# A change to a kernel

A Trainium2 kernel in Tile. Each change is traced through the code before it is run; then its result is given, and at the end why.

## The inputs

From the reference program:

~~~python
D_MODEL = 1024
BATCH = 1
SEQ = 256
DEPTH = 2
GRID_W = 64
CTX_LEN = 256
N_EVEN = (DEPTH + 1) // 2
N_ODD = DEPTH // 2
N_MOD = 9
D_FF = 2816
NORM_EPS = 1e-6
MIX_WIDTH = D_MODEL
A_WIDTH = MIX_WIDTH // 2
A_HEADS = 4
A_QK_DIM = A_WIDTH // (2 * A_HEADS)
A_V_DIM = 2 * A_QK_DIM
B_WIDTH = MIX_WIDTH - A_WIDTH
AB_IN = 3 * A_WIDTH + 3 * B_WIDTH
HY_IN = 3 * B_WIDTH
HY_ORDER = 2
HY_SHORT = 3
HY_EMB = 33
HY_BANDS = (HY_EMB - 1) // 2
HY_FILTER_HID = 64
HY_INNER = 2
HY_FILTER_STD = 0.03
HY_TARGET = 1e-2
HY_MAX_DECAY = math.log(HY_TARGET) / 0.3
HY_MIN_DECAY = math.log(HY_TARGET) / 1.5
C_WIDTH = MIX_WIDTH
C_HEADS = 16
C_HEAD_DIM = C_WIDTH // C_HEADS
NA_ROWS_MAX = 8
NA_COLS = 16
ROPE_BASE = 10000.0
QBLOCK = 128
kernel_name = 'hybrid_diffattn_hyena_natten_macaron_dit'
~~~

The reference program's inputs, by name, type and shape:

~~~text
x: float32 [1, 256, 1024]
c: float32 [1, 1024]
ctx: float32 [1, 256, 1024]
c_ctx: float32 [1024]
mod_w: float32 [2, 1024, 9216]
mod_b: float32 [2, 9216]
norm_w: float32 [2, 3, 1024]
ffn_w1: float32 [2, 2, 1024, 2816]
ffn_w3: float32 [2, 2, 1024, 2816]
ffn_w2: float32 [2, 2, 2816, 1024]
ab_w_in: float32 [1, 1024, 3072]
ab_w_out: float32 [1, 1024, 1024]
diff_lambda: float32 [1, 4, 64]
diff_subln_w: float32 [1, 128]
hy_conv_w: float32 [1, 3, 1536]
hy_conv_b: float32 [1, 1536]
hy_f_w0: float32 [1, 33, 64]
hy_f_b0: float32 [1, 64]
hy_f_w1: float32 [1, 2, 64, 64]
hy_f_b1: float32 [1, 2, 64]
hy_f_freq: float32 [1, 64]
hy_f_wout: float32 [1, 64, 2048]
hy_bias: float32 [1, 2, 512]
na_w_in: float32 [1, 1024, 3072]
na_w_out: float32 [1, 1024, 1024]
na_rpb: float32 [1, 16, 15, 31]
final_norm_w: float32 [1024]
~~~

## The kernel

This version passes the check below. Parts that the changes do not touch are left out, as marked.

~~~python
import math
from contextlib import ExitStack
import numpy as np
import concourse.bass as bass
import concourse.tile as tile
from concourse import mybir
from concourse._compat import with_exitstack
F32 = mybir.dt.float32
F32R = mybir.dt.float32r
AF = mybir.ActivationFunctionType
ALU = mybir.AluOpType
AX = mybir.AxisListType
PSUM = bass.MemoryType.PSUM
DRAM = bass.MemoryType.DRAM
P = 128
D = 1024
NDC = D // P
LAT = 256
TOK = 512
DFF = 2816
FB = 256
NFB = DFF // FB
EPS = 1e-6
LAM_INIT = 0.8 - 0.6 * math.exp(-0.3 * 0)
MAGIC = 1.5 * 2.0**23
TWO_PI = 2.0 * math.pi
PI_LO = 3.1415925
C1 = 6.28125
C2 = float(np.float32(math.floor((TWO_PI - C1) * 2.0**20) / 2.0**20))
C3 = TWO_PI - C1 - C2
NEG = -1.0e30
# ... lines 32 to 38 stand in the diff
KEPT_W = CST_W + NDC * TOK + 920
def constants():
    f32 = np.float32
    cst = np.zeros((P, CST_W), f32)
    cst[:, _CO["ident"]] = np.eye(P)
# ... lines 44 to 52 stand in the diff
    ok = (k[None] >= start[:, None]) & (k[None] < start[:, None] + 16)
    cst[:, _CO["mask"]] = np.tile(np.where(ok, 0.0, NEG), (2, 1))
    n = LAT
    t = np.linspace(0.0, 1.0, n, dtype=f32)
    w = f32(2.0 * math.pi / n) * np.arange(n, dtype=f32)
    bands = np.linspace(1e-4, 15, 16, dtype=f32)
    ang = (bands[:, None] * w[None]).astype(f32).astype(np.float64)
    tmp[:33] = np.concatenate([t[None].astype(np.float64), np.cos(ang), -np.sin(ang)])
    inv = (f32(10000.0) ** (-np.arange(16, dtype=f32) / f32(16))).astype(f32)
    tt = np.arange(n)
    pos = np.stack([tt // 64, tt % 64]).astype(f32)
    d = np.arange(P) % 64
    a = (pos[d // 32] * inv[d % 16][:, None]).astype(f32).astype(np.float64)
# ... lines 66 to 83 stand in the diff
    def tile(self, shape, dt, **kw):
        size = 4 * math.prod(shape[1:])
        if size >= 1024:
            kw["align_bytes"] = min(size & -size, 2048)
        return self.pool.tile(shape, dt, **kw)
@with_exitstack
def tile_dit(ctx: ExitStack, tc: tile.TileContext, a: dict, out: bass.AP, dbg=None):
# ... lines 91 to 103 stand in the diff
    pd = ctx.enter_context(tc.tile_pool(name="pd", bufs=2, space=PSUM))
    ps_ = ctx.enter_context(tc.tile_pool(name="ps", bufs=2, space=PSUM))
    dr = ctx.enter_context(tc.tile_pool(name="dr", bufs=1, space=DRAM))
    def pair(pool, tag, dt, name):
        t = pool.tile([P, 2, TOK], dt, tag=tag, name=name)
        return t[:, 0], t[:, 1]
    def H(dt=F32R, name="h"):
        return pair(hp, "h", dt, name)
    def G(dt=F32R, name="g"):
        return pair(gp, "g", dt, name)
    def M(dt=F32R, name="m"):
        return pair(mp, "m", dt, name)
    def T(dt=F32, w=TOK, name="t"):
        return tp.tile([P, w], dt, tag="t", name=name)
    def X(name="x"):
        return xp.tile([P, LAT], F32, tag="x", name=name)
    def PU():
        return pu.tile([P, TOK], F32, tag="u", name="pu")
    def PD():
        return pd.tile([P, TOK], F32, tag="d", name="pd")
    def PS():
        return ps_.tile([P, TOK], F32, tag="s", name="ps")
    V = nc.vector
    S = nc.scalar
    def split(hi, lo, src, eng=V):
        S.activation(hi, src, AF.Copy)
        eng.tensor_tensor(lo, src, hi.bitcast(F32), op=ALU.subtract)
    def mm3(ps, wh, wl, xh, xl, start, stop):
        nc.tensor.matmul(ps, wh, xh, start=start, stop=False)
        nc.tensor.matmul(ps, wh, xl, start=False, stop=False)
        nc.tensor.matmul(ps, wl, xh, start=False, stop=stop)
    kept = const.tile([P, KEPT_W], F32, name="kept")
    used = [0]
    def keep(w):
        used[0] += w
        return kept[:, used[0] - w : used[0]]
    cst = keep(CST_W)
    nc.sync.dma_start(cst, a["cst"])
# ... lines 142 to 148 stand in the diff
    V.memset(nhalf, -0.5)
    w0 = T(name="w0")
    nc.sync.dma_start(w0[:33, :64], a["hy_f_w0"][0])
    nc.sync.dma_start(w0[:33, 192:448], a["tmp"][:33])
    nc.sync.dma_start(w0[:64, 64:192].rearrange("p (i f) -> p i f", i=2), a["hy_f_w1"][0].rearrange("i p f -> p i f"))
# ... lines 154 to 162 stand in the diff
    V.tensor_copy(fcol, pst[:, 16:20])
    sF = keep(NDC * 38).rearrange("p (k f) -> p k f", k=NDC)
    V.memset(sF, 0.0)
    S.activation(sF[:, :, 6:8], pst[:, :16].rearrange("p (s k) -> p k s", s=2), AF.Silu)
    prow = T(name="prow")
    V.memset(prow[:, :128], 0.0)
    ROWS = {}
    r = 0
    for nm, src, n in (
        ("nw", a["norm_w"].rearrange("l i (k p) -> (l i k) p", p=P), 48),
        ("fw", a["final_norm_w"].rearrange("(k p) -> k p", p=P), 8),
        ("cw", a["hy_conv_w"].rearrange("o j (k p) -> (o j k) p", p=P), 36),
# ... lines 175 to 181 stand in the diff
    pst = PS()
    nc.tensor.transpose(pst[:, :P], prow[:, :P], ident)
    V.tensor_copy(pcol, pst[:, :P])
    def col(nm, i=0, n=1):
        return pcol[:, ROWS[nm] + i : ROWS[nm] + i + n]
    modb = keep(144).rearrange("p (l f) -> p l f", l=2)
    for l in range(2):
        mrow = T(name="mrow")
        nc.gpsimd.dma_start(mrow[:72, :P], a["mod_b"][l].rearrange("(k p) -> k p", p=P))
        pst = PS()
        nc.tensor.transpose(pst[:, :72], mrow[:72, :P], ident[:72, :72])
        V.tensor_copy(modb[:, l], pst[:, :72])
    res = [keep(TOK) for d in range(NDC)]
    modT = [keep(144).rearrange("p (k s) -> p k s", s=2) for l in range(2)]
    def raw():
        return wp.tile([P, 8, 256], F32, tag="raw", bufs=3, name="raw")
    def mod_rows(l, i, k, n, f):
        return a["mod_w"][l][P * k : P * k + P * n, D * i + f[0] : D * i + f[1]]
    def mod_finish(l, batch, sums):
        for b, i in enumerate(batch):
            V.tensor_tensor(
                modT[l][:, 8 * i : 8 * i + 8].rearrange("p (h q) s -> p h q s", h=2),
                sums(b),
                modb[:, l, 8 * i : 8 * i + 8].rearrange("p (h q) -> p h q", h=2).unsqueeze(3).to_broadcast([P, 2, 4, 2]),
# ... lines 206 to 231 stand in the diff
                                 tile_position=(0, 32 * j))
        if not last:
            return
        part = sp.tile([P, 512], F32, tag="part", bufs=1, name="part")
        S.activation(part, ps, AF.Copy)
        ps2 = PS()
        n = 4 * len(batch)
        for q in range(4):
            nc.tensor.matmul(ps2[:, n * q : n * q + n], part[:, P * q : P * q + P], sel[:, :n], start=True, stop=True)
        mod_finish(l, batch, lambda b: ps2[:, : 4 * n].rearrange("p (q b h s) -> p b h q s", q=4, h=2, s=2)[:, b])
    def mod_row(l, batch, i, k):
        mw = gp.tile([P, 2, 512], F32, tag="g", name="mw")
        nc.sync.dma_start(mw, mod_rows(l, i, k, 1, (0, D)).rearrange("p (h f) -> p h f", h=2))
# ... lines 245 to 256 left out
        ps = mod_acc["ps"]
# ... lines 258 to 269 left out
    for l, bs in ((0, ((4, 3, 5), (7, 6, 8))), (1, ((1, 0, 2), (4, 3, 5), (7, 6, 8)))):
        mod_queue += [x for b in bs for i in b for x in [(mod_row, l, b, i, k) for k in range(NDC)] + [(mod_sum, l, b, i)]]
    for x in range(len(mod_queue) - 3, -1, -1):
        if mod_queue[x][0] == mod_sum:
            mod_queue.insert(x + 2, mod_queue.pop(x))
    def mod_some(n):
        for _ in range(n):
            if mod_queue:
                f, *x = mod_queue.pop(0)
                f(*x)
    def mod_until(l, i):
        n = [x for x, m in enumerate(mod_queue) if m[1] == l and m[3] == i]
        if n:
# ... lines 283 to 317 stand in the diff
        for i in range(3):
            ps = PD()
            if i == 0:
                nc.tensor.matmul(ps[:64, :256], w0[:33, :64], w0[:33, 192:448], start=True, stop=True)
            else:
                nc.tensor.matmul(ps[:64, :256], w0[:64, 64 * i : 64 * i + 64], hid, start=True, stop=True)
            x = T(name="fx")[:64, :LAT]
            V.tensor_scalar(x, ps[:64, :256], fcol[:64, i : i + 1], freq, op0=ALU.add, op1=ALU.mult)
            n = T(name="fn")[:64, :LAT]
            V.tensor_scalar(n, x, 1.0 / TWO_PI, MAGIC, op0=ALU.mult, op1=ALU.add)
            V.tensor_scalar(n, n, MAGIC, None, op0=ALU.subtract)
            for cc in (C1, C2, C3):
                V.scalar_tensor_tensor(x, n, -cc, x, op0=ALU.mult, op1=ALU.add)
            V.tensor_scalar(x, x, PI_LO, -PI_LO, op0=ALU.min, op1=ALU.max)
            if i < 2:
                hid = T(name="hid")[:64, :LAT]
                S.activation(hid, x, AF.Sin)
        hid = T(name="hid")
        for q in range(2):
            S.activation(hid[:64, LAT * q : LAT * q + LAT], x, AF.Sin)
            S.activation(hid[64:, LAT * q : LAT * q + LAT], x, AF.Sin, scale=1.0 - 2 * q)
            V.memset(hid[64:, LAT * q : LAT * q + 1], 0.0)
        return hid
    taps = {}
    def filter_taps(o, psum, hid, wo, win, skip, tab):
        aa, bb = taps[o] = [], []
# ... lines 344 to 381 stand in the diff
        for d in range(NDC):
            q = acc if d == 0 else X("sq")
            S.activation(q, res[d][:, sl], AF.Square)
            if 0 < d < NDC - 1:
                V.tensor_tensor(acc, acc, q, op=ALU.add)
        st = PS()
        for t in range(2):
            ts_ = slice(P * t, P * t + P)
            nc.tensor.matmul(st[:, t : t + 1], acc[:, ts_], ones, start=True, stop=False)
            nc.tensor.matmul(st[:, t : t + 1], q[:, ts_], ones, start=False, stop=True)
        rs = sp.tile([P, 2], F32, tag="rs", name="rs")
        V.tensor_scalar(rs, st[:, :2], 1.0 / D, EPS, op0=ALU.mult, op1=ALU.add)
        nc.gpsimd.tensor_tensor(rs, rs, nhalf[:, :2], op=ALU.pow)
        return rs
    def token_rstd(s):
        rs = token_rs(s)
# ... lines 398 to 400 left out
        bs = sp.tile([P, LAT], F32, tag="bs", name="bs")
        S.activation(bs, bc[:, :LAT], AF.Copy)
        return bs
    class Adaln:
        def __init__(self, l, k):
            self.l, self.k, self.h, self.bs = l, k, [], {}
        def stats(self, s):
            self.bs[s] = token_rstd(s)
        def stream(self, s):
            l, k = self.l, self.k
            if s not in self.bs:
                self.stats(s)
            bs = self.bs[s]
            sl = slice(LAT * s, LAT * s + LAT)
            A = sp.tile([P, 8], F32, tag="A", name="A")
            V.scalar_tensor_tensor(A, modT[l][:, (3 * k + 1) * 8 : (3 * k + 2) * 8, s], 1.0,
                                   col("nw", (3 * l + k) * 8, 8), op0=ALU.add, op1=ALU.mult)
            for d in range(NDC):
                if len(self.h) == d:
                    self.h.append(H(name="h"))
                hi, lo = self.h[d]
                B = modT[l][:, 3 * k * 8 + d, s : s + 1]
                x = X("xr")
                V.scalar_tensor_tensor(x, res[d][:, sl], A[:, d : d + 1], bs, op0=ALU.mult, op1=ALU.mult)
                S.activation(hi[:, sl], x, AF.Identity, bias=B)
                V.scalar_tensor_tensor(lo[:, sl], x, B, hi[:, sl].bitcast(F32), op0=ALU.add, op1=ALU.subtract)
    def whalf(src, name, shape=(8, P), eng=V):
        hi = wp.tile([P, *shape], F32R, tag="whi", name=name + "h")
        lo = wp.tile([P, *shape], F32R, tag="wlo", name=name + "l")
        split(hi, lo, src, eng)
        return hi, lo
    def wload(src):
        w = raw()
        nc.sync.dma_start(w, src.rearrange("(k p) f -> p k f", p=P))
        return w
    def pieces(r):
        return [whalf(r[:, :, P * c : P * c + P], "w") for c in range(2)]
    def gates(l, i, half):
        g = sp.tile([P, 8, 2], F32, tag="gate", name="gate")
        V.tensor_scalar(g, modT[l][:, 8 * i : 8 * i + 8, :], 0.5 if half else 1.0, None, op0=ALU.mult)
        return g
    def add_gated(d, ps, g, s, o=None):
        sl = slice(LAT * s, LAT * s + LAT)
        po = sl if o is None else slice(o, o + LAT)
        V.scalar_tensor_tensor(res[d][:, sl], ps[:, po], g[:, d, s : s + 1], res[d][:, sl], op0=ALU.mult, op1=ALU.add)
    def products(outs, ws, h, sl):
        for k in range(NDC):
            for ps, (wh, wl) in zip(outs, ws):
# ... lines 449 to 456 stand in the diff
        all_ = span(streams)
        w1, w3, w2 = a["ffn_w1"][l, j], a["ffn_w3"][l, j], a["ffn_w2"][l, j]
        def up(b, c):
            parts = [span([s]) for s in streams] if b == NFB - 1 and c == 1 else [all_]
            if b == 0:
                p1, p3 = first[2 * c : 2 * c + 2]
            else:
                p1, p3 = [PD() if (b, c) == (1, 0) else PU() for _ in range(2)]
                w = [whalf(r[:, :, P * c : P * c + P], "w") for r in raws[b]]
            sg = T(name="sg")
            g = G(name="g")
            for sl in parts:
# ... lines 469 to 501 left out
        n = len(streams)
        ws = ws or ffn_first(l, j, nc.gpsimd)
        first = [PU() for _ in range(4)]
        for s in streams:
            products(first, ws, h, span([s]))
        for b in range(NFB):
            if b > 0:
                raws[b] = [wload(w[:, FB * b : FB * b + FB]) for w in (w1, w3)]
            up(b, 0)
            if b == 1:
                mods(-1)
                gate = gates(l, 6 * j + 2, True)
            if b > 0 and b % n == 0:
# ... lines 515 to 527 stand in the diff
        for s in streams:
            products(outs, ws, h, span([s]))
        for i, ps in enumerate(outs):
            emits[i // 2](i % 2, ps)
    def project_v(src, n0, h, emit, psum):
        r = wload(src[:, n0 : n0 + FB])
        ws = [whalf(r[:, 4 * kk : 4 * kk + 4], "v", (4, FB)) for kk in range(2)]
        for t in range(4):
            ps = psum()
            sl = slice(P * t, P * t + P)
            for k in range(NDC):
                wh, wl = ws[k // 4]
                mm3(ps[:, :FB], h[k][0][:, sl], h[k][1][:, sl], wh[:, k % 4], wl[:, k % 4], k == 0, k == 7)
            emit(t, ps)
    def out_project(src, ks, z, gate, streams, mods=None, after=None):
        n = len(ks)
        m = 8 // n
        for b in range(n // 2):
            w = raw().rearrange("p a b -> p (a b)").rearrange("p (k f) -> p k f", k=n)
            nc.sync.dma_start(w, src[P * ks[0] : P * ks[0] + P * n, FB * m * b : FB * m * b + FB * m].rearrange("(k p) f -> p k f", p=P))
            ws = [whalf(w[:, :, P * m * c : P * m * c + P * m], "w", (n, P * m)) for c in range(2)]
            last = after and b == n // 2 - 1
            outs = [(ws[c], i) for c in range(2) for i in range(m)]
            for ss in ([[s] for s in streams] if last else [streams]):
                sl = span(ss)
                wd = sl.stop - sl.start
                for q, ((wh, wl), i) in enumerate(outs):
                    if q % 2 == 0 or wd == TOK:
                        ps = PD()
                    o = q % 2 * LAT if wd == LAT else 0
                    cs = slice(P * i, P * i + P)
                    for k in range(n):
                        mm3(ps[:, o : o + wd], wh[:, k, cs], wl[:, k, cs], *[x[:, sl] for x in z[k]], k == 0, k == n - 1)
                    for s in ss:
                        add_gated(2 * m * b + q, ps[:, o : o + wd], gate, s, LAT * s - sl.start)
                if last:
                    after(ss[0])
            if mods:
                mods(b)
# ... lines 567 to 584 left out
    def mixer_ab(ad, mods, after):
# ... lines 586 to 591 left out
        V.tensor_reduce(lsum, lpr, axis=AX.X, op=ALU.add)
# ... lines 593 to 595 left out
        V.tensor_scalar(nlam, nlam, LAM_INIT, None, op0=ALU.subtract)
        sub8 = keep(1)
        V.tensor_scalar(sub8, col("sw"), 1.0 - LAM_INIT, None, op0=ALU.mult)
        win, wout = a["ab_w_in"][0], a["ab_w_out"][0]
        rope = T(name="rope")
# ... lines 601 to 604 left out
        def emit_qk(o):
            def emit(i, ps):
                i += o
                scale = 0.125 if i < 4 else 1.0
                hi, lo = qk[i] = G(name="qk")
                u, sw = X("u"), X("sw")
                S.activation(u, ps[:, :LAT], AF.Copy, scale=scale)
                S.activation(hi[:, LAT:], ps[:, LAT:], AF.Copy, scale=scale)
                V.scalar_tensor_tensor(lo[:, LAT:], ps[:, LAT:], scale, hi[:, LAT:].bitcast(F32), op0=ALU.mult, op1=ALU.subtract)
                V.stream_shuffle(sw, u, list(range(16, 32)) + list(range(16)))
                nc.gpsimd.tensor_tensor(u, u, cosT, op=ALU.mult)
                V.tensor_tensor(sw, sw, sinT, op=ALU.mult)
                V.tensor_tensor(u, u, sw, op=ALU.add)
                split(hi[:, :LAT], lo[:, :LAT], u)
            return emit
        vs = {}
        def emit_v(b):
            def emit(t, ps):
                if b == 0:
                    vs[t] = M(name="v")
                sl = slice(FB * b, FB * b + FB)
                split(vs[t][0][:, sl], vs[t][1][:, sl], ps[:, :FB])
            return emit
        oT = {}
        def head(hd):
# ... lines 630 to 632 left out
            for s in range(2):
                nk = 4 if s == 0 else 2
                n = P * nk
                at = [PS() for _ in range(nk // 2)]
                for qt in range(2):
                    qs = slice(LAT * s + P * qt, LAT * s + P * qt + P)
                    pss = [PU(), PU()]
                    for i in range(3):
                        for m in range(2):
                            pr = slice(64 * m, 64 * m + 64)
                            nc.tensor.matmul(pss[m][:, :n], (qh, qh, ql)[i][pr, qs], (kh, kl, kh)[i][pr, TOK - n :],
# ... lines 644 to 646 left out
                    V.tensor_tensor(s1[:, 3:4], s1[:, 2:3], nlam, op=ALU.mult)
                    S.activation(e1[:, :n], e1[:, :n], AF.Copy, scale=s1[:, 3:4])
                    V.scalar_tensor_tensor(e0[:, :n], e0[:, :n], s0[:, 2:3], e1[:, :n], op0=ALU.mult, op1=ALU.add)
                    transposed(at, e0, nk, qt)
                po = PU()
# ... lines 652 to 658 stand in the diff
                ch = o + i
                w0, w1, w2 = (col("cw", 12 * j + ch) for j in range(3))
                y = T(name="cv")
                S.activation(y, ps, AF.Identity, scale=w1, bias=col("cb", ch))
                y3 = y.rearrange("p (s t) -> p s t", s=2)
                p3 = ps.rearrange("p (s t) -> p s t", s=2)
# ... lines 665 to 747 stand in the diff
            for i, hd in enumerate(hds):
                q = T(name="sq")
                S.activation(q, oT[hd], AF.Square)
                for t in range(4):
                    nc.tensor.matmul(st[:, 4 * i + t : 4 * i + t + 1], q[:, P * t : P * t + P], ones, start=True, stop=True)
            n = 4 * len(hds)
            rs = sp.tile([P, 16], F32, tag="rs16", name="rs16")
            V.tensor_scalar(rs[:, :n], st[:, :n], 1.0 / P, EPS, op0=ALU.mult, op1=ALU.add)
            nc.gpsimd.tensor_tensor(rs[:, :n], rs[:, :n], nhalf[:, :n], op=ALU.pow)
            for i, hd in enumerate(hds):
                bc = PS()
                for t in range(4):
                    k = 4 * i + t
                    nc.tensor.matmul(bc[:, P * t : P * t + P], rs[:, k : k + 1].to_broadcast([P, P]), ident, start=True, stop=True)
                x = T(name="on")
# ... lines 763 to 808 stand in the diff
        rpb = a["na_rpb"]
        mask = cst[:, _CO["mask"]].unsqueeze(1).to_broadcast([P, 6, 64])
        z, qs, ks, vs = [], {}, {}, {}
        def turned(x):
            return x.rearrange("p (r c) -> p r c", r=4)[:, :, ::-1]
        def project_q(half):
            qt_ = gp.tile([P, 2, 2, LAT], F32R, tag="g", name="q")
            qs[half] = [(qt_[:, i, 0], qt_[:, i, 1]) for i in range(2)]
            def emit(i, ps):
                u = X("u")
                S.activation(turned(u), ps[:, :LAT].rearrange("p (r c) -> p r c", r=4), AF.Copy, scale=0.125)
                split(*qs[half][i], u)
# ... lines 821 to 824 left out
        def project_vs(half):
            vt = vs[half] = [(mp, fp)[half % 2].tile([P, 2, 4, 2, 64], F32R, tag="mf"[half % 2], name="v") for _ in range(2)]
            def emit(t, ps):
# ... lines 828 to 830 left out
        def position(hd):
            b = T(name="bias")[:, :384]
            b3 = b.rearrange("p (e c) -> p e c", e=6)
            for r2 in range(2):
                src = bass.AP(tensor=rpb.tensor, offset=hd * 465 + (5 - r2) * 31 - 48, ap=[[1, 64], [31, 6], [1, 64]])
# ... lines 836 to 838 left out
        def scores(half, i):
# ... lines 840 to 842 left out
            for qt in range(2):
# ... lines 844 to 846 left out
                for x, y, n in ((qh, kh, 0), (qh, kl, 1), (ql, kh, 2)):
                    for m in range(2):
                        pr = slice(64 * m, 64 * m + 64)
# ... lines 850 to 861 left out
        def values(half, i, es):
            vt = vs[half]
            po = PU()
            for m in range(2):
                at = [PS() for _ in range(2)]
# ... lines 867 to 887 left out
        gate = gates(1, 5, False)
# ... lines 889 to 905 left out
    def final():
        rs = token_rs(0)
        ob = [G(F32, name="ob") for _ in range(2)]
        ps = [[PU() for _ in range(2)] for _ in range(2)]
        for d in range(NDC):
            x = X("fin")
            S.activation(x, res[d][:, :LAT], AF.Copy, scale=col("fw", d))
            for t in range(2):
                nc.tensor.transpose(ps[t][d // 4][:, P * (d % 4) : P * (d % 4) + P], x[:, P * t : P * t + P], ident)
        for hf in range(2):
            for t in range(2):
                if t:
                    V.tensor_scalar(ob[t][hf], ps[t][hf], rs[:, t : t + 1], None, op0=ALU.mult)
                else:
                    S.activation(ob[t][hf], ps[t][hf], AF.Copy, scale=rs[:, t : t + 1])
                nc.sync.dma_start(out[0, P * t : P * t + P, 512 * hf : 512 * hf + 512], ob[t][hf])
    def tap(nm):
        if dbg and nm in dbg["taps"]:
            for d in range(NDC):
                nc.sync.dma_start(dbg["taps"][nm][d], res[d])
# ... lines 926 to 953 stand in the diff
        def f(s):
            if s == 0:
                mod_until(l, 3 * k)
            ads[l, k].stream(s)
        return f
    def mods(ns, first=None, until=None):
        def f(b, part=0):
            if b < 0:
                if first:
                    mod_until(*first)
            elif b < NFB - 2:
                mod_some(ns[part])
# ... lines 966 to 985 left out
def kernel(**inputs):
# ... lines 987 to 1000 left out
    for i, (shape, dtype) in enumerate(_OUTS):
        dt = _mybir.dt.from_np(_np.dtype(dtype))
        outs.append(nc.dram_tensor(f"out_{i}_dram", shape, dt, kind="ExternalOutput").ap())
# ... lines 1004 to 1008 left out
~~~

## The check

Each version is built for the chip and then run in the instruction-level simulator with its race detector on. The run must end, and the outputs must be finite and agree with the reference within bounds. A version can fail by a data race, a semaphore race, a deadlock, NaN or inf, wrong values, a read of memory that it has not written, or a refusal by the build. The simulator fills memory that was never written with NaN and refuses most reads of bytes that still belong to an earlier tile. Tile gives a tile its slot at its first write; tiles of one tag take their slots in the order in which the code first writes them, while other ready work may be reordered; a deadlock over slots is found when the kernel is built.

## Change 1, to the kernel above

~~~diff
--- before.py
+++ after.py
@@ -32,7 +32,7 @@
 NT = 10
 _CO = {}
 _n = 0
-for _name, _w in (("ident", 128), ("sel", 8), ("row", 63), ("wf", 3), ("mask", 64)):
+for _name, _w in (("ident", 128), ("sel", 8), ("row", 63), ("mask", 64)):
     _CO[_name] = slice(_n, _n + _w)
     _n += _w
 CST_W = _n
@@ -44,9 +44,6 @@
     tmp = np.zeros((P, 256), f32)
     cst[:, _CO["sel"]] = np.tile(np.eye(32)[:, :8], (4, 1))
     cst[:, _CO["row"]] = np.arange(63) == 31
-    wf = np.full((P, 3), 2.0 / 512)
-    wf[0] = 1.0 / 512, 2.0 / 512, 0.0
-    cst[:, _CO["wf"]] = wf
     c = 63 - np.arange(64)
     start = np.clip(c - 8, 0, 48)
     k = np.arange(64)
@@ -66,18 +63,17 @@
     rope = np.zeros((P, 2 * n), f32)
     rope[:, :n] = np.cos(a)
     rope[:, n:] = np.sin(a) * np.where((d % 32) < 16, -1.0, 1.0)[:, None]
-    tf = np.outer(np.arange(n), np.arange(n)) % 512
-    th = tf * (2.0 * math.pi / 512)
-    fc = np.cos(th)
-    fs = -np.sin(th)
-    fs[:, 0] = (-1.0) ** np.arange(n)
+    at = np.concatenate([np.arange(0, n, 2), np.arange(1, n, 2)])
+    th = np.outer(at, 2 * np.arange(P) + 1) % 1024 * (2.0 * math.pi / 1024)
+    fc, fs = np.cos(th), -np.sin(th)
+    sg = np.repeat([1.0, -1.0], P)[:, None]
+    halves = lambda m: m.reshape(2, P, -1).transpose(1, 0, 2).reshape(P, -1)
+    dft = np.concatenate([halves(fc), halves(fs), fc.T, fs.T, (sg * fc).T, (-sg * fs).T], 1).astype(f32)
     lo = math.log(1e-2) / 1.5
     hi = math.log(1e-2) / 0.3
     deltas = np.abs(np.linspace(lo, hi, 512, dtype=f32))
     win = np.exp((-t[:, None] * deltas[None]).astype(f32).astype(np.float64))
-    rows = lambda m: m.reshape(2, P, -1).transpose(1, 0, 2).reshape(P, -1)
-    dft = np.concatenate([rows(fc), rows(fs), rows(fs.T)], 1).astype(f32)
-    return {"cst": cst, "rope": rope, "tmp": tmp, "dft": dft, "win": rows(win).astype(f32)}
+    return {"cst": cst, "rope": rope, "tmp": tmp, "dft": dft, "win": halves(win[at] / 256).astype(f32)}
 class _Pool:
     def __init__(self, pool):
         self.pool = pool
@@ -91,13 +87,13 @@
     nc = tc.nc
     dbg = dbg or {}
     const = ctx.enter_context(tc.tile_pool(name="const", bufs=1))
-    wp = _Pool(ctx.enter_context(tc.tile_pool(name="wp", bufs=4)))
+    wp = _Pool(ctx.enter_context(tc.tile_pool(name="wp", bufs=3)))
     hp = _Pool(ctx.enter_context(tc.tile_pool(name="hp", bufs=8)))
     gp = _Pool(ctx.enter_context(tc.tile_pool(name="gp", bufs=10)))
     mp = _Pool(ctx.enter_context(tc.tile_pool(name="mp", bufs=6)))
     fp = _Pool(ctx.enter_context(tc.tile_pool(name="fp", bufs=3)))
+    tb = _Pool(ctx.enter_context(tc.tile_pool(name="tb", bufs=3)))
     tp = _Pool(ctx.enter_context(tc.tile_pool(name="tp", bufs=NT)))
-    mwp = _Pool(ctx.enter_context(tc.tile_pool(name="mwp", bufs=2)))
     xp = _Pool(ctx.enter_context(tc.tile_pool(name="xp", bufs=6)))
     sp = _Pool(ctx.enter_context(tc.tile_pool(name="sp", bufs=2)))
     pu = ctx.enter_context(tc.tile_pool(name="pu", bufs=4, space=PSUM))
@@ -142,7 +138,6 @@
     ident = cst[:, _CO["ident"]]
     sel = cst[:, _CO["sel"]]
     row = cst[:, _CO["row"]]
-    wf = cst[:, _CO["wf"]]
     ones = keep(1)
     V.memset(ones, 1.0)
     nhalf = keep(32)
@@ -154,9 +149,9 @@
     crow = T(name="crow")
     V.memset(crow[:20, :P], 0.0)
     for s, src in enumerate((a["c"].rearrange("o (k p) -> (o k) p", p=P), a["c_ctx"].rearrange("(k p) -> k p", p=P))):
-        nc.gpsimd.dma_start(crow[8 * s : 8 * s + 8, :P], src)
-    for r, src in ((16, a["hy_f_b0"]), (17, a["hy_f_b1"][0]), (19, a["hy_f_freq"])):
-        nc.gpsimd.dma_start(crow[r : r + src.shape[0], :64], src)
+        nc.scalar.dma_start(crow[8 * s : 8 * s + 8, :P], src)
+    for r, src in ((16, a["hy_f_b0"]), (17, a["hy_f_b1"][0, 0:1]), (18, a["hy_f_b1"][0, 1:2]), (19, a["hy_f_freq"])):
+        nc.scalar.dma_start(crow[r : r + 1, :64], src)
     pst = PS()
     nc.tensor.transpose(pst[:, :20], crow[:20, :P], ident[:20, :20])
     fcol = keep(4)
@@ -175,7 +170,7 @@
         ("cb", a["hy_conv_b"].rearrange("o (k p) -> (o k) p", p=P), 12),
         ("sw", a["diff_subln_w"], 1),
     ):
-        nc.gpsimd.dma_start(prow[r : r + n, : src.shape[1]], src)
+        (nc.scalar if nm == "nw" else nc.gpsimd).dma_start(prow[r : r + n, : src.shape[1]], src)
         ROWS[nm] = r
         r += n
     pcol = keep(P)
@@ -206,26 +201,16 @@
                 op=ALU.add,
             )
     mod_acc = {}
-    mod_rest = {}
-    def mod_load(l, i, g, mws=None):
-        mws = mws or [gp.tile([P, 2, 512], F32, tag="g", name="mw") for _ in range(2)]
-        for c in range(2):
-            k0 = 4 * (g % 2) + 2 * c
-            nc.sync.dma_start(mws[c], mod_rows(l, i, k0, 2, (512 * (g // 2), 512 * (g // 2) + 512)).rearrange("(k p) f -> p k f", p=P))
-        return mws
-    mwa = [mwp.tile([P, 8, 2, 512], F32, tag="mw", name="mw") for _ in range(2)]
-    def mod_ahead(n, l, i):
-        for g in range(4):
-            mod_rest[i, g] = mod_load(l, i, g, [mwa[g // 2][:, 4 * n + 2 * (g % 2) + c] for c in range(2)])
     def mod_group(l, batch, i, g):
         u = 2 * batch.index(i) + g // 2
         first, last = u == 0 and g % 2 == 0, u == 2 * len(batch) - 1 and g % 2 == 1
         if first:
             mod_acc["ps"] = PS()
         ps = mod_acc["ps"]
-        mws = mod_rest.pop((i, g), None) or mod_load(l, i, g)
-        for c, mw in enumerate(mws):
+        for c in range(2):
             k0 = 4 * (g % 2) + 2 * c
+            mw = gp.tile([P, 2, 512], F32, tag="g", name="mw")
+            nc.sync.dma_start(mw, mod_rows(l, i, k0, 2, (512 * (g // 2), 512 * (g // 2) + 512)).rearrange("(k p) f -> p k f", p=P))
             for k in range(2):
                 j = 2 * c + k
                 nc.tensor.matmul(ps[32 * j : 32 * j + 32], sF[:, k0 + k, 6 - 2 * u : 38 - 2 * u], mw[:, k], start=first, stop=last,
@@ -283,35 +268,32 @@
             mod_some(n[-1] + 1)
     TR = [[dr.tile([P, 512], F32, name=f"TR{o}{f}") for f in range(2)] for o in range(2)]
     TI = [[dr.tile([P, 512], F32, name=f"TI{o}{f}") for f in range(2)] for o in range(2)]
-    TN = [dr.tile([1, 512], F32, name=f"TN{o}") for o in range(2)]
     def load_x(s):
         xin = raw().rearrange("p a b -> p (a b)").rearrange("p (t c) -> p t c", t=2)
         nc.sync.dma_start(xin, a[("x", "ctx")[s]][0].rearrange("(t p) c -> p t c", p=P))
-        return xin
-    def take_x(s, xin):
         for d in range(NDC):
             pst = PU()
             for t in range(2):
                 nc.tensor.transpose(pst[:, P * t : P * t + P], xin[:, t, P * d : P * d + P], ident)
             S.activation(res[d][:, LAT * s : LAT * s + LAT], pst[:, :LAT], AF.Copy)
-    def tables(n, hi, lo):
-        for i in range(n):
+    def tables(first, n, hi, lo):
+        for i in range(first, first + n):
             r = T(name="dftr")
             nc.sync.dma_start(r, a["dft"][:, 512 * i : 512 * i + 512])
             split(hi(i), lo(i), r)
     def filter_tables():
-        wo = mp.tile([P, 2, TOK], F32, tag="m", name="wo")
-        src = a["hy_f_wout"][0].rearrange("j (o i c) -> j o i c", o=2, i=2)
-        for i in range(2):
-            nc.scalar.dma_start(wo[64 * i : 64 * i + 64], src[:, :, i])
+        wo = M(F32, name="wo")
+        for o in range(2):
+            for i in range(2):
+                nc.sync.dma_start(wo[o][64 * i : 64 * i + 64], a["hy_f_wout"][0][:, 1024 * o + 512 * i : 1024 * o + 512 * i + 512])
         win = fp.tile([P, 2, TOK], F32, tag="f", name="win")
-        nc.scalar.dma_start(win, a["win"].rearrange("p (a c) -> p a c", a=2))
+        nc.sync.dma_start(win, a["win"].rearrange("p (a c) -> p a c", a=2))
         skip = M(F32, name="skip")
         for o in range(2):
             nc.gpsimd.dma_start(skip[o][0:1], a["hy_bias"][0][o : o + 1])
-        tab = [pair(fp, "f", F32R, "tab") for _ in range(2)]
-        tables(2, lambda i: tab[i][0], lambda i: tab[i][1])
-        return [wo[:, 0], wo[:, 1]], [win[:, 0], win[:, 1]], skip, tab
+        tab = pair(fp, "f", F32R, "tab")
+        tables(0, 1, lambda i: tab[0], lambda i: tab[1])
+        return wo, [win[:, 0], win[:, 1]], skip, tab
     def filter_hidden(w0):
         freq = fcol[:64, 3:4]
         hid = None
@@ -344,38 +326,32 @@
         for t in range(2):
             for q, ls in enumerate((aa, bb)):
                 ps = psum()
-                nc.tensor.matmul(ps, hid[:, LAT * q + P * t : LAT * q + P * t + P], wo[o], start=True, stop=True)
+                nc.tensor.matmul(ps, hid[:, LAT * q + t : LAT * q + LAT : 2], wo[o], start=True, stop=True)
                 y = T(name="smdf")
                 V.tensor_tensor(y, ps, win[t], op=ALU.mult)
                 if t == 0 and q == 0:
-                    V.tensor_tensor(y[0:1], y[0:1], skip[o][0:1], op=ALU.add)
+                    V.scalar_tensor_tensor(y[0:1], skip[o][0:1], 1.0 / 256, y[0:1], op0=ALU.mult, op1=ALU.add)
                 hl_ = M(name="flt")
                 split(*hl_, y)
                 ls.append(hl_)
-    def filter_spectra(o, fs, psum, tab):
-        v4 = lambda x: x.rearrange("p (t f) -> p t f", t=2)
-        (ch, cl), (sh, sl_) = [(v4(x), v4(y)) for x, y in tab]
-        aa, bb = taps[o]
-        for f in fs:
-            sl = slice(P * f, P * f + P)
-            pr = psum()
-            pi = psum()
-            for t in range(2):
-                mm3(pr, ch[:, t, sl], cl[:, t, sl], *aa[t], t == 0, t == 1)
-            for t in range(2):
-                mm3(pi, sh[:, t, sl], sl_[:, t, sl], *bb[t], t == 0, t == 1)
-            tr, ti = T(name="tr"), T(name="ti")
-            S.activation(tr, pr, AF.Copy, scale=wf[:, f : f + 1])
-            S.activation(ti, pi, AF.Copy, scale=wf[:, 2 - f : 3 - f])
-            if f == 0:
-                pn = psum()
-                for t in range(2):
-                    mm3(pn, sh[:, t, sl], sl_[:, t, sl], *aa[t], t == 0, t == 1)
-                tn = T(name="tn")[0:1]
-                S.activation(tn, pn[0:1], AF.Copy, scale=wf[0:1, f : f + 1])
-                nc.scalar.dma_start(TN[o], tn)
-            nc.scalar.dma_start(TR[o][f], tr)
-            nc.scalar.dma_start(TI[o][f], ti)
+    def butterfly(psum, tab, ev, od):
+        (th, tl), (e, o) = tab, (psum(), psum())
+        mm3(o, th[:, 1], tl[:, 1], *od, True, True)
+        mm3(e, th[:, 0], tl[:, 0], *ev, True, True)
+        x, y = T(name="bo"), T(name="bs")
+        S.activation(x, o, AF.Copy)
+        V.tensor_tensor(y, e, x, op=ALU.add)
+        return e, x, y
+    def filter_spectra(o, parts, psum, tab):
+        tabs = [[x.rearrange("p (i t f) -> p i t f", i=2, t=2)[:, i] for x in tab] for i in range(2)]
+        for i in parts:
+            e, x, y = butterfly(psum, tabs[i], *taps[o][i])
+            if i == 0:
+                V.tensor_tensor(x, e, x, op=ALU.subtract)
+            else:
+                V.tensor_tensor(x, x, e, op=ALU.subtract)
+            for f, v in enumerate((y, x)):
+                nc.scalar.dma_start((TR, TI)[i][o][f], v)
     def token_rs(s):
         sl = slice(LAT * s, LAT * s + LAT)
         acc = X("acc")
@@ -449,8 +425,8 @@
                 mm3(ps[:, sl], wh[:, k], wl[:, k], h[k][0][:, sl], h[k][1][:, sl], k == 0, k == NDC - 1)
     def span(streams):
         return slice(LAT * streams[0], LAT * streams[-1] + LAT)
-    def ffn_first(l, j, eng=V, rs=None):
-        r1, r3 = rs or [wload(a[nm][l, j][:, :FB]) for nm in ("ffn_w1", "ffn_w3")]
+    def ffn_first(l, j, eng=V):
+        r1, r3 = [wload(a[nm][l, j][:, :FB]) for nm in ("ffn_w1", "ffn_w3")]
         return [whalf(r[:, :, P * c : P * c + P], "w", eng=eng) for c in range(2) for r in (r1, r3)]
     def ffn(l, j, streams, ad, mods, after, ws=None):
         h = ad.h
@@ -515,13 +491,14 @@
                 down(range(b - n, b))
             up(b, 1)
         down((NFB - 1,))
-    def project(src, n0, n, h, emit, psum, streams=(0, 1)):
+    def project(src, n0, n, h, emit, psum, streams=(0, 1), after=lambda: None):
         for b in range(n // 2):
             ws = pieces(wload(src[:, n0 + FB * b : n0 + FB * b + FB]))
             for c in range(2):
                 ps = psum()
                 products([ps], [ws[c]], h, span(streams))
                 emit(2 * b + c, ps)
+                after()
     def project_first(src, n0s, h, emits, streams=(0, 1)):
         ws = [w for n0 in n0s for w in pieces(wload(src[:, n0 : n0 + FB]))]
         outs = [PU() for _ in ws]
@@ -652,7 +629,7 @@
                 hs = slice(P * hd, P * hd + P)
                 weighted(po, at, nk, lambda kt: [x[:, hs] for x in vs[kt + 4 - nk]])
                 S.activation(oT[hd][:, LAT * s : LAT * s + LAT], po[:, :LAT], AF.Copy)
-        VX = {k: [dr.tile([P, TOK], F32, name=f"{k}{t}") for t in range(4)] for k in ("hv", "hx", "hz")}
+        HX = dr.tile([P, 4, TOK], F32, name="HX")
         X2 = [dr.tile([P, TOK], F32, name=f"X2{i}") for i in range(4)]
         def emit_hy(o):
             def emit(i, ps):
@@ -665,83 +642,104 @@
                 V.scalar_tensor_tensor(y3[:, :, 1:], p3[:, :, :255], w0, y3[:, :, 1:], op0=ALU.mult, op1=ALU.add)
                 V.scalar_tensor_tensor(y3[:, :, :255], p3[:, :, 1:], w2, y3[:, :, :255], op0=ALU.mult, op1=ALU.add)
                 if 4 <= ch < 8:
-                    nc.sync.dma_start(X2[ch - 4], y)
+                    nc.gpsimd.dma_start(X2[ch - 4], y)
                     return
                 pst = PS()
                 for t in range(4):
-                    nc.tensor.transpose(pst[:, P * t : P * t + P], y[:, P * t : P * t + P], ident)
+                    nc.tensor.transpose(pst[:, P * t : P * t + P], y[:, LAT * (t // 2) + t % 2 : LAT * (t // 2) + LAT : 2], ident)
                 cs = slice(P * (ch % 4), P * (ch % 4) + P)
+                if ch >= 8:
+                    for s in range(2):
+                        if ch == 8:
+                            tokens[0, s] = [mp.tile([P, 2, TOK], F32R, tag="m", name="vy") for _ in range(2)]
+                        split(*[x[:, :, cs] for x in tokens[0, s]], pst[:, LAT * s : LAT * s + LAT].rearrange("p (t c) -> p t c", t=2))
+                    return
                 yt = T(name="cvt")
                 S.activation(yt, pst, AF.Copy)
-                for t in range(4):
-                    nc.sync.dma_start(VX["hv" if ch >= 8 else "hx"][t][:, cs], yt[:, P * t : P * t + P])
+                nc.gpsimd.dma_start(HX[:, :, cs], yt.rearrange("p (t c) -> p t c", t=4))
             return emit
-        tf = {}
+        tf, tokens, zb = {}, {}, []
         def load_filters(o):
             for f in range(2):
                 tf[o, f] = pair(fp, "f", F32, "tf")
                 nc.gpsimd.dma_start(tf[o, f][0], TR[o][f])
                 nc.gpsimd.dma_start(tf[o, f][1], TI[o][f])
-        tokens = {}
-        def load_tokens(src, s):
-            sp_ = tokens[src, s] = [mp.tile([P, 2, TOK], F32R, tag="m", name="vy") for _ in range(2)]
-            for t in range(2):
-                x = T(name="hv")
-                nc.sync.dma_start(x, VX[src][2 * s + t])
-                split(sp_[0][:, t], sp_[1][:, t], x)
+        def spectrum(o, s):
+            xs = tokens[o, s]
+            xr, xi = [butterfly(PU, tabs[i], *[[x[:, t] for x in xs] for t in range(2)]) for i in range(2)]
+            V.tensor_tensor(xr[1], xr[0], xr[1], op=ALU.subtract)
+            V.tensor_tensor(xi[1], xi[1], xi[0], op=ALU.subtract)
+            yield
+            ys = []
+            for f in range(2):
+                (tr, ti), r, i = tf[o, f], (xr[2], xr[1])[f], (xi[2], xi[1])[f]
+                u1, u2 = T(name="u1"), T(name="u2")
+                V.tensor_tensor(u1, r, tr, op=ALU.mult)
+                V.tensor_tensor(u2, i, ti, op=ALU.mult)
+                V.tensor_tensor(u1, u1, u2, op=ALU.subtract)
+                V.tensor_tensor(r, r, ti, op=ALU.mult)
+                V.tensor_tensor(i, i, tr, op=ALU.mult)
+                V.tensor_tensor(r, r, i, op=ALU.add)
+                ys += [u1, r]
+                yield
+            if o == 0:
+                rl, il, rh, ih = ys
+                c, d = T(name="c"), T(name="d")
+                V.tensor_tensor(c, rl, rh, op=ALU.add)
+                V.tensor_tensor(d, il, ih, op=ALU.subtract)
+                V.tensor_tensor(rl, rl, rh, op=ALU.subtract)
+                V.tensor_tensor(il, il, ih, op=ALU.add)
+                ys = [c, d, rl, il]
+                yield
+            y = spectra[o, s] = [G(name="y") for _ in range(4)]
+            for g, x in zip(y, ys):
+                split(*g, x)
+            yield
         spectra = {}
-        def spectrum(psum, src, s, o):
-            if (src, s) not in tokens:
-                load_tokens(src, s)
-            sp_ = tokens[src, s]
-            y = spectra[o, s] = []
-            for f in range(2):
-                sl = slice(P * f, P * f + P)
-                pr, pi = psum(), psum()
-                for i, ps in ((0, pr), (1, pi)):
-                    for t in range(2):
-                        mm3(ps, th[i][:, t, sl], tl[i][:, t, sl], sp_[0][:, t], sp_[1][:, t], t == 0, t == 1)
-                tr, ti = tf[o, f]
-                tn_ = tn[o] if f == 0 else tr
-                yf = []
-                for x0, x1_, op in ((tr, ti, ALU.subtract), (ti, tn_, ALU.add)):
-                    u1, u2 = T(name="u1"), T(name="u2")
-                    V.tensor_tensor(u1, pr, x0, op=ALU.mult)
-                    V.tensor_tensor(u2, pi, x1_, op=ALU.mult)
-                    V.tensor_tensor(u1, u1, u2, op=op)
-                    g = (G, H)[s](name="y")
-                    split(*g, u1)
-                    yf.append(g)
-                y.append(yf)
-        def conv1(s, pinv=PS):
+        def conv1(s):
             y = spectra[0, s]
+            xs = tokens[1, s] = [mp.tile([P, 2, TOK], F32R, tag="m", name="vy") for _ in range(2)]
             for t in range(2):
                 sl = slice(P * t, P * t + P)
-                ps = pinv()
-                for f in range(2):
-                    mm3(ps, th[0][:, f, sl], tl[0][:, f, sl], *y[f][0], f == 0, False)
-                    mm3(ps, th[2][:, f, sl], tl[2][:, f, sl], *y[f][1], False, f == 1)
+                ps = PS()
+                for i in range(2):
+                    mm3(ps, inv[0][i][0][:, sl], inv[0][i][1][:, sl], *y[2 * t + i], i == 0, i == 1)
                 x = T(name="hx")
-                nc.sync.dma_start(x, VX["hx"][2 * s + t])
+                nc.gpsimd.dma_start(x, HX[:, 2 * s + t])
                 V.tensor_tensor(x, x, ps, op=ALU.mult)
-                nc.sync.dma_start(VX["hz"][2 * s + t], x)
-        zb = []
-        def conv2(s, pinv=PS):
+                split(xs[0][:, t], xs[1][:, t], x)
+        def conv2(s, chs):
             y = spectra[1, s]
             sl = slice(LAT * s, LAT * s + LAT)
-            for ch in range(4):
+            for ch in chs:
                 cs = slice(P * ch, P * ch + P)
-                ps = pinv()
+                ps = PS()
                 for f in range(2):
-                    (rh, rl), (ih, il) = y[f]
-                    mm3(ps[:, :LAT], rh[:, cs], rl[:, cs], th[0][:, f], tl[0][:, f], f == 0, False)
-                    mm3(ps[:, :LAT], ih[:, cs], il[:, cs], th[2][:, f], tl[2][:, f], False, f == 1)
+                    for i in range(2):
+                        mm3(ps[:, :LAT], *[v[:, cs] for v in y[2 * f + i]], *inv[f][i], f == 0 and i == 0, f == 1 and i == 1)
                 x = X("x2")
-                nc.sync.dma_start(x, X2[ch][:, sl])
-                V.tensor_tensor(x, x, ps[:, :LAT], op=ALU.mult)
+                nc.gpsimd.dma_start(x, X2[ch][:, sl])
+                x3 = x.rearrange("p (a t) -> p a t", t=2)
+                V.tensor_tensor(x3, x3, ps[:, :LAT].rearrange("p (t a) -> p a t", t=2), op=ALU.mult)
                 if s == 0:
-                    zb.append(H(name="z"))
-                split(zb[ch][0][:, sl], zb[ch][1][:, sl], x)
+                    zb.append(mp.tile([P, 2, TOK], F32R, tag="m", name="zb"))
+                split(zb[ch][:, 0, sl], zb[ch][:, 1, sl], x)
+        def convolutions():
+            for o in range(2):
+                load_filters(o)
+                for s in range(2):
+                    yield from spectrum(o, s)
+                    if o == 0:
+                        conv1(s)
+                        yield
+                    else:
+                        for i in range(2):
+                            conv2(s, (2 * i, 2 * i + 1))
+                            yield
+        hyena = convolutions()
+        def step(n=1):
+            for _ in range(n):
+                next(hyena, None)
         za = []
         def norms(hds):
             st = PS()
@@ -763,46 +761,35 @@
                 V.scalar_tensor_tensor(x, oT[hd], sub8, bc, op0=ALU.mult, op1=ALU.mult)
                 za.append(G(name="z"))
                 split(*za[hd], x)
-        project_first(win, (0, 512), h, (emit_qk(0), emit_qk(4)))
-        project(win, 1536, 2, h, emit_hy(0), PD)
-        project(win, 768, 2, h, emit_qk(6), PD)
-        project_v(win, 1024, h, emit_v(0), PU)
+        tab = [tb.tile([P, 2, TOK], F32R, tag="tb", name="tab") for i in range(3)]
+        tables(0, 3, lambda i: tab[i][:, 0], lambda i: tab[i][:, 1])
+        tabs = [[tab[0][:, x].rearrange("p (i t f) -> p i t f", i=2, t=2)[:, i] for x in range(2)] for i in range(2)]
+        inv = [[[tab[1 + f][:, x, LAT * i : LAT * i + LAT] for x in range(2)] for i in range(2)] for f in range(2)]
+        project_first(win, (2560, 2816), h, (emit_hy(8), emit_hy(10)))
+        for n0, emit in ((1536, emit_hy(0)), (1792, emit_hy(2)), (0, emit_qk(0)), (512, emit_qk(4))):
+            project(win, n0, 2, h, emit, PD, after=step)
+        project_v(win, 1024, h, emit_v(0), PD)
+        step(2)
         head(0)
-        project(win, 2816, 2, h, emit_hy(10), PD)
-        project(win, 2560, 2, h, emit_hy(8), PD)
+        step()
+        project(win, 2048, 2, h, emit_hy(4), PD, after=step)
         head(1)
-        load_tokens("hv", 0)
-        project(win, 256, 2, h, emit_qk(2), PD)
-        load_tokens("hv", 1)
-        project(win, 1792, 2, h, emit_hy(2), PD)
+        step()
+        norms((0, 1))
+        project(win, 2304, 2, h, emit_hy(6), PD, after=step)
+        project(win, 256, 2, h, emit_qk(2), PD, after=step)
+        project(win, 768, 2, h, emit_qk(6), PD, after=step)
         project_v(win, 1280, h, emit_v(1), PD)
-        tab = [wp.tile([P, 2, TOK], F32R, tag=("whi", "wlo", "wlo")[i], name="tab") for i in range(3)]
-        tables(3, lambda i: tab[i][:, 0], lambda i: tab[i][:, 1])
-        th, tl = [[t[:, x].rearrange("p (t f) -> p t f", t=2) for t in tab] for x in range(2)]
-        tn = pair(fp, "f", F32, "tn")
-        for o in range(2):
-            nc.gpsimd.dma_start(tn[o][1:], TR[o][0][1:])
-            nc.gpsimd.dma_start(tn[o][0:1], TN[o])
-        norms((0, 1))
+        step(2)
         head(2)
-        project(win, 2048, 2, h, emit_hy(4), PD)
+        step()
         head(3)
-        load_filters(0)
-        project(win, 2304, 2, h, emit_hy(6), PD)
-        spectrum(PU, "hv", 0, 0)
+        step(99)
         norms((2, 3))
-        conv1(0)
-        spectrum(PU, "hv", 1, 0)
-        load_filters(1)
-        conv1(1)
-        spectrum(PU, "hz", 0, 1)
-        spectrum(PU, "hz", 1, 1)
-        conv2(0)
-        conv2(1)
         gate = gates(0, 5, False)
-        out_project(wout, range(4), za, gate, [0, 1])
+        out_project(wout, range(4, 8), [(x[:, 0], x[:, 1]) for x in zb], gate, [0, 1])
         mods(-1)
-        out_project(wout, range(4, 8), zb, gate, [0, 1], None, after)
+        out_project(wout, range(4), za, gate, [0, 1], None, after)
     def mixer_c(ad, mods, after):
         win, wout = a["na_w_in"][0], a["na_w_out"][0]
         h = ad.h
@@ -926,28 +913,27 @@
     both = [0, 1]
     none = lambda *b: None
     ads = {(l, k): Adaln(l, k) for l in range(2) for k in range(3)}
-    xin = load_x(0)
+    load_x(0)
+    mod_some(1)
+    load_x(1)
+    ads[0, 0].stats(0)
+    mod_some(1)
+    ads[0, 0].stats(1)
+    hid = filter_hidden(w0)
+    mod_some(1)
+    mod_some(1)
+    mod_some(1)
     flt = filter_tables()
-    mod_ahead(0, 0, 1)
-    cin = load_x(1)
-    mod_ahead(1, 0, 0)
-    hid = filter_hidden(w0)
-    take_x(0, xin)
-    mod_some(2)
-    take_x(1, cin)
-    ads[0, 0].stats(0)
-    ads[0, 0].stats(1)
     filter_taps(0, PU, hid, *flt)
-    mod_some(2)
+    mod_some(1)
     filter_taps(1, PU, hid, *flt)
+    mod_some(1)
+    mod_some(1)
     filter_spectra(0, (0,), PU, flt[-1])
-    mod_some(1)
+    first = ffn_first(0, 0)
+    ads[0, 0].stream(0)
     filter_spectra(0, (1,), PU, flt[-1])
-    mod_some(1)
-    first = ffn_first(0, 0)
     filter_spectra(1, (0,), PU, flt[-1])
-    mod_some(2)
-    ads[0, 0].stream(0)
     filter_spectra(1, (1,), PU, flt[-1])
     ads[0, 0].stream(1)
     def then(l, k):
~~~

### Trace

1. The diff, hunk by hunk.
- `wf` leaves `cst`, so CST_W drops from 266 to 263.
- `dft` becomes 1536 columns on odd frequencies; `win` is reordered even/odd and divided by 256.
- `wp` goes from bufs 4 to 3, `tb` (3 slots of 4 KiB) is added, and `mwp` goes.
- `crow` and one `prow` load move to the scalar queue.
- `mod_load`, `mod_ahead` and `mod_rest` go; `mod_group` loads into tag "g".
- `TN` goes; `load_x` absorbs `take_x`; `tables` gains `first`; `filter_tables` uses one tab.
- `filter_taps` reads `hid` with stride 2; `butterfly` and a new `filter_spectra` appear.
- `ffn_first` loses `rs`; `project` gains `after`.
- The VX tensors become one `HX`; hv tokens stay in SBUF (tag "m"); `zb` moves from "h" to "m".
- `spectrum`, `conv1` and `conv2` are driven by the generator `hyena`, and `mixer_ab` and the prologue are reordered.

2. Table shapes. `halves(fc)` and `halves(fs)` are 256 columns each, and the four transposes are 256 each: 512 + 1024 = 1536 = 3·512. `tables(0, 3, ...)` reads exactly that. `tab[0]` viewed as "(i t f)" matches fc halves then fs halves. `tab[1]` is fc.T, fs.T and `tab[2]` is the signed pair, as `inv[f][i]` expects.

3. Forward arithmetic. The angle is t(2k+1)π/512 for k < 128. The other frequencies are π−θ. There cos(t(π−θ)) is +cos for even t and −cos for odd t, so the high part is e−o. This is `V.tensor_tensor(x, e, x, op=ALU.subtract)`. For −sin, the even part flips sign, so the high part is o−e, which is the `else` line. `y` is the sum and goes to f=0. `spectrum` picks `(xr[2], xr[1])[f]`, low then high, which agrees with TR and TI.

4. Product and inverse. `u1 = r*tr - i*ti` is formed before `r` and `i` are overwritten; then r·ti + i·tr. For o=0, even samples need (rl+rh)·fc + (il−ih)·fs, and odd ones (rl−rh)·fc + (il+ih)·fs. `c` and `d` are computed before `rl` and `il` are updated, and `y[2 * t + i]` selects them. For o=1 the high table is sg·fc, −sg·fs, the same identity. The 256 frequencies plus their conjugates make a 512-point sum, so the scale is 2/512 = 1/256, carried by `win` and by the skip's `1.0 / 256`. Is there wraparound? Lags −255..255 on inputs 0..255 reach −255..510, and wrapping by 512 never lands in 0..255. This closes.

5. Token order. The transposes take `LAT*(t//2) + t%2` with step 2: 128 columns, s-major then parity. `HX[:, 2 * s + t]` and `x[:, t]` agree. `conv2` writes through "(a t)" against PSUM "(t a)", undoing the order. Row 0 with t=0 is token 0, so the skip lands on tap 0.

6. Who writes before who reads? hv channels 8..11 come from `project_first(win, (2560, 2816)...)`, before any step. `conv1(0)` is step 6; HX channels 0..3 come from the first two projects, steps 1 to 4. `conv2(0)` is step 17 and X2 is finished by the chunk before step 16. `head(0)` needs qk 0 and 4, emitted in projects 3 and 4. TR/TI are DRAM tiles, so their write-to-read order is tracked.

7. Does wp=3 deadlock `ffn_first`, which makes four hi/lo pairs? The fourth `whi` write needs a slot from ws[0]. ws[0]'s readers are matmuls into `first[0]`, independent of ws[3] and of `first[3]`. The k-major code order would block, but ready work may be reordered, so ws[0]'s matmuls for all k and both streams can run first. `stream(1)` uses tags x and h and no wp slot. `project_first` has the same shape. No cycle, though it rests on the reordering.

8. Tag "m", six slots. Filters: wo, skip and four taps make 6, then `filter_taps(1)` wants 4. wo and skip free after its own multiplies; `filter_spectra(0, ...)` frees the rest and does not need taps 1. The waiting `y` tiles hold at most 4 of 10 T slots, beside `hid`, so two remain for `bo` and `bs`.

9. In `mixer_ab`, at step 12 `conv1(1)` wants 2 while vs holds 4 and tokens[1,0] holds 2. Its release is the butterfly of step 13, which needs only PU, T and tables. Held T: two hx, rope, oT if it is T, plus four butterfly tiles, at most 8 or 9. It proceeds.

10. At steps 17 and 18 zb wants 4. Slots come from tokens[1,1] (butterfly of step 19) and from vs (after `head(3)`). Meanwhile up to four `x2` tiles wait in tag x, which has 6, leaving two for `u` and `sw` of `emit_qk(6)`: exactly enough. The butterfly takes no X tile. zb[0], zb[1] then complete, and zb[2], zb[3] wait for the heads, which read no zb. `conv2(1, (2, 3))` comes after `head(3)`. PS tiles are freed by the multiply, not by the split. What head's left-out lines take from tags x and t is not visible.

11. Tag "g", ten slots: at step 22 za 2, qk 2,3,6,7 and four y make 10. y(1,0) is freed by `conv2(0)`'s matmuls, which need no zb slot. At step 11 it is qk 1 and 5 and the one `oT` tile of heads 0 and 1, plus 4. Tag "f": two tf live in code order, three slots. Tag "t" at yields: the generator holds 4 (after c,d also 4), with rope 5, leaving 5 for `head(1)` or `norms`.

12. PSUM. A butterfly pair for i=0 and 1 takes four PU; the `o` tiles free after the ACT copy. Each vector op takes one PSUM input. `mod_acc["ps"]` holds one PS slot through eight `mod_some` calls (2+3+1+2 = 8, the old total), leaving one for `st` and then `bc`. Each F32R operand in the changed lines is written by `split`; no GpSimd op reads PSUM.

13. Space. `mwp` gave back 64 KiB and wp 8 KiB; `tb` adds 12 KiB. This shrinks. In the printed lines no use of `wf`, `TN`, `tn`, `mwa` or `take_x` remains.

14. Weighing. The arithmetic closes on every factor and sign, and the producers precede the readers. The riskiest access is zb's first write in tag "m", overcommitted at steps 17 and 18. It is closed by the butterfly reading tokens[1,1] without needing an X or M slot, and by heads that free vs. The next risk is wp=3 with four live pairs, closed by the independence of `first[0]` from ws[3]. Deadlock over slots is the leftover risk; a pass is the forecast.

Verdict before the run: it passes the check (chance of passing: 73 in 100).

### Result

The version passed the check. It also gave the right result on a Trainium2 chip.

## Why change 1 passed

A near version produced NaN or inf:

~~~text
NonfiniteError: X22_3512 has 32768 nan elements, 100%
~~~

From that version to this one:

~~~diff
--- before.py
+++ after.py
@@ -777,7 +777,7 @@
         step()
         norms((0, 1))
+        project(win, 2304, 2, h, emit_hy(6), PD, after=step)
         project(win, 256, 2, h, emit_qk(2), PD, after=step)
         project(win, 768, 2, h, emit_qk(6), PD, after=step)
-        project(win, 2304, 2, h, emit_hy(6), PD, after=step)
         project_v(win, 1280, h, emit_v(1), PD)
         step(2)
~~~

The new schedule can most easily break where a `step` overtakes the projection that feeds it. `project(..., after=step)` calls `step` after each of its two emits. By the code, `convolutions()` yields six times per stream in each order, so step 17 runs `conv2(0, (0, 1))` and step 18 runs `conv2(0, (2, 3))`. Step 18 loads `X2[2]` and `X2[3]`.

Those tiles are written only by channels 6 and 7, from `project(win, 2304, 2, h, emit_hy(6), PD, after=step)`. Here that line comes right after `norms((0, 1))`, so channel 6 is emitted before step 15 and channel 7 before step 16.

In the near version the `emit_qk(2)` and `emit_qk(6)` projections take steps 15 to 18. Channels 6 and 7 are emitted before steps 19 and 20, after their load has been issued in code order.

The message names `X22`, which is `name=f"X2{i}"` with i = 2. Its 32768 elements are 128 × 256, the slice `X2[ch][:, sl]` for s = 0, all NaN from memory never written.

The deciding rule comes from the code and the stated check: the write must stand before the read in code order, since dependency tracking cannot order a read after a write issued later.

The trace in hindsight. The forecast was right. Step 6 decided it: "X2 is finished by the chunk before step 16" holds, and `X2[2]` and `X2[3]` are first read at step 18. Step 14 ranked tag "m" above this ordering.

Step 8 is false in "so two remain": with four `y` and `hid` held, ten slots leave five. Step 10's count in tag x holds for this version: both emits of `emit_qk(6)` follow step 18, so up to four `x2` tiles can be held and two slots are left.

The pass settles the slot doubts of steps 7 to 11. Step 7 leaned on reordering. Steps 6, 9, 10 and 11 leaned on left-out head lines.

To carry over. When a generator's pieces are interleaved with projections through a step callback, number the yields and the step calls, and check that each DRAM tile a piece loads is written by code standing before that step.
